# A change to a kernel

A Trainium2 kernel in raw Bass. Each change is traced through the code before it is run; then its result is given, and at the end why.

## The inputs

From the reference program:

~~~python
D_MODEL = 1024
BATCH = 1
SEQ = 256
DEPTH = 1
N_META = 16
D_MIX = D_MODEL
D_HYENA = D_MIX // 2
D_HGRN = D_MIX - D_HYENA
HYENA_ORDER = 2
SHORT_CONV = 3
FILTER_EMB = 33
FILTER_BANDS = (FILTER_EMB - 1) // 2
FILTER_HIDDEN = 64
DECAY_TARGET = 1e-2
FAST_DECAY_PCT = 0.3
SLOW_DECAY_PCT = 1.5
HGRN_HEAD_DIM = 128
HGRN_HEADS = D_HGRN // HGRN_HEAD_DIM
CHUNK = 64
N_GROUPS = 8
EXPERTS_PER_GROUP = 8
N_EXPERTS = N_GROUPS * EXPERTS_PER_GROUP
TOP_K = 2
D_EXPERT = D_MODEL // 2
MOE_BLOCK = 128
D_HYENA_PROJ = (HYENA_ORDER + 1) * D_HYENA
D_HGRN_PROJ = 5 * D_HGRN
D_IN_PROJ = D_HYENA_PROJ + D_HGRN_PROJ
EPS = 1e-6
DEPTH_2 = 2
N_MEM = 256
N_BRANCH = 5
BRANCH_WIDTH = D_MODEL // 2
N_HEADS = 4
HEAD_DIM = BRANCH_WIDTH // N_HEADS
SB_BLOCK = 128
GMLP_BLOCK = 128
GM_GROUPS = 4
CONV_WIDTH = 4
ROPE_BASE = 10000.0
_first_inputs = second_inputs
_narrow_inputs = second_inputs
_drawn_inputs = setup_inputs
def setup_inputs(seed=0):
    out = dict(first_inputs(seed))
    for name, value in second_inputs(seed + 1).items():
        if name != "x":
            out[name + "_2"] = value
    return out
def setup_inputs(seed=0):
    import zlib
    import numpy as np
    out = dict(_drawn_inputs(seed))
    spreads = {}
    factors = {'lb_bwd': 4.615,
     'b_fgate_2': 26.088,
     'hgrn_norm': 3.975,
     'filt_freq': 3.375,
     'hyena_norm': 2.772,
     'norm_ffn': 3.011}
    for name, (base, spread) in spreads.items():
        noise = np.random.default_rng([zlib.crc32(name.encode()), seed]).standard_normal(out[name].shape)
        drawn = base * np.exp(spread * noise) if base else spread * noise
        out[name] = jnp.asarray(drawn.astype(out[name].dtype))
    for name, factor in factors.items():
        out[name] = (out[name] * factor).astype(out[name].dtype)
    return out
~~~

## The kernel

This version passes the check below. Parts that the changes do not touch are left out, as marked.

~~~python
import math
from contextlib import ExitStack
import numpy as np
import concourse.bass as bass
from concourse import mybir
F32 = mybir.dt.float32
I32 = mybir.dt.int32
ALU = mybir.AluOpType
ACT = mybir.ActivationFunctionType
AX = mybir.AxisListType.X
P = 128
D = 1024
KD = D // P
SEQ = 256
META = 16
T = META + SEQ
HALF = D // 2
HY = 3 * HALF // P
HG = 5 * HALF // P
CH = 64
NCH = 4
CHH = T // NCH
MIDH = CHH // 2
assert NCH * CHH == T
NF = T
TW = [P, P, T - 2 * P]
NE, NG, EPG = 64, 8, 8
CAP = 32
GRP = 4
# ... lines 30 to 32 left out
NH, HD = 4, 128
NC2 = SEQ // CH
NBR = 5
# ... lines 36 to 42 left out
BIG = 1e30
SCALE = HD ** -0.5
# ... lines 45 to 53 stand in the diff
               ("ml_v",), ("ml_o",), ("ml_z",), ("rt_q", "rt_k"), ("rt_v",), ("gm_u",), ("rt_z", "gm_z")]
MEM_GROUPS = (("mem_k",), ("mem_v",))
ON_TOKENS = ("mem_v", "sb_v", "ml_v", "rt_v", "gm_v")
MERGE_ORDER = (4, 0, 1, 3, 2)
SHARED_W = 28300
class Pack:
    def __init__(self):
        self.parts, self.at, self.n = [], {}, 0
# ... lines 62 to 65 left out
        self.at[name] = (self.n, a.shape[1])
# ... lines 67 to 74 left out
def shape_constants():
# ... lines 76 to 90 left out
    half = HD // 2
# ... lines 92 to 106 left out
    earlier = np.zeros((P, SEQ))
# ... lines 108 to 111 left out
    for at, kt, qs in ((0, 0, np.arange(SEQ)), (SEQ, 1, np.arange(P, SEQ))):
# ... lines 113 to 167 left out
class Chain:
    def __init__(self, eng, sem):
        self.eng, self.sem, self.base, self.n = eng, sem, 0, 0
    def tick(self, ins):
        self.n += 1
        ins.then_inc(self.sem, 1)
    def link(self, ins):
        self.tick(ins)
        self.eng.wait_ge(self.sem, self.base + self.n)
# ... lines 177 to 180 left out
class Layout:
    def __init__(self, arena, at=0):
        self.arena, self.at = arena, at
    def take(self, *dims):
        n = int(np.prod(dims))
        v = self.arena[:, self.at:self.at + n]
        self.at += n
        if len(dims) == 2:
            v = v.rearrange("p (a b) -> p a b", b=dims[1])
        elif len(dims) == 3:
            v = v.rearrange("p (a b c) -> p a b c", b=dims[1], c=dims[2])
        return v
def norm_squares(act, src, squares, done):
    act.activation(squares, src, ACT.Square).then_inc(done, 1)
def norm_sum(pe, ones, squares, n, out, done):
    for k in range(n):
        last = pe.matmul(out, ones, squares[:, k, :], start=(k == 0), stop=(k == n - 1))
    last.then_inc(done, 1)
def norm_rstd(act, chain, out, total, width, eps, done):
    chain.link(act.activation(out, total, ACT.Ln, bias=eps, scale=1.0 / width))
    act.activation(out, out, ACT.Exp, scale=-0.5).then_inc(done, 1)
def build_program(nc, d, spot):
    with ExitStack() as ctx:
        named = {}
        def sem(name):
            if name not in named:
                named[name] = nc.alloc_semaphore(name)
            return named[name]
        ring = ctx.enter_context(nc.sbuf_tensor("ring", [P, RING, WSLOT], F32))
        arena = ctx.enter_context(nc.sbuf_tensor("arena", [P, SHARED_W], F32))
        rounds = ctx.enter_context(nc.sbuf_tensor("rounds", [P, 2], I32))
        pos_i = ctx.enter_context(nc.sbuf_tensor("pos_i", [P, SEQ], I32))
        ps = ctx.enter_context(nc.psum_tensor("ps", [P, 8, 512], F32))
# ... lines 214 to 217 left out
        lb = lay.take(2, 3, 4)
        h = lay.take(KD, T)
        a = lay.take(KD, T)
        rstd = lay.take(T)
# ... lines 222 to 225 left out
        def C(name, rows=P):
            at, w = spot["shape"][name]
            return const[0:rows, at:at + w]
        def P1(name, i=None, rows=P):
            at, w = spot["first"][name]
            return param1[0:rows, at:at + w] if i is None else param1[0:rows, at + i:at + i + 1]
        ident, ones, eps = C("ident"), C("ones"), C("eps")
        m1 = Layout(arena, free_at)
        four = m1.take(4, 3, NF)
        cosm, sinm, icos, isin = (four[:, j] for j in range(4))
# ... lines 236 to 242 stand in the diff
        sig = m2.take(2, T)
        assert m2.at <= 2 * WSLOT
        def xr(v):
            return v.rearrange("p a b -> p (a b)")
# ... lines 247 to 293 left out
        ly.at = kept_at
        rt_q, rt_k, rt_v = ly.take(4, SEQ), ly.take(4, SEQ), ly.take(2, HALF)
        ly.at = kept_at + 2 * KD * SEQ
# ... lines 297 to 352 left out
        JEXP_AT = {"sb_z": (0, 1), "xa_z": (4, 1), "ml_z": (8, 1), "rt_z": (12, 2), "gm_z": (13, 2)}
# ... lines 354 to 394 left out
                def strip(name, s, lhs=an):
                    u = plan.unit_at[name]
                    if s == 0:
                        unit_in(u)
                    t = unit_slot(u).rearrange("p (s k m) -> p s k m", s=4, k=KD)
                    j = job(name, s)
                    evacuated(pe, j - 2)
                    for k in range(KD):
                        if (name, s) == ("sb_q", 0):
                            w("pre_n", KD, k + 1)
                        last = pe.matmul(ps[:, j % 2, 0:SEQ], t[:, s, k, :], lhs[:, k, :], start=(k == 0), stop=(k == KD - 1))
                    last.then_inc(sem("job"), 1)
# ... lines 407 to 630 left out
                def take(name, i, dst, scale=None):
                    j = job(name, i)
                    job_done(act, j)
                    src = ps[:, j % 2, :] if name in ON_TOKENS else ps[:, j % 2, 0:SEQ]
                    if name == "sb_v":
                        scale = pre_col[:, i:i + 1]
                    ins = act.copy(dst, src) if scale is None else act.mul(dst, src, scale)
                    ins.then_inc(sem(f"job_out{j % 2}"), 1)
# ... lines 639 to 756 left out
                def head_rstd(tag, at):
                    w(f"{tag}_var", 1, 1)
                    link(act.activation(xr(hn_r), ps[:, at:at + 2, :].rearrange("p a b -> p (a b)"), ACT.Ln, bias=eps))
                    act.activation(xr(hn_r), xr(hn_r), ACT.Exp, scale=-0.5).then_inc(sem(f"{tag}_r"), 1)
# ... lines 761 to 791 left out
        def layers_dve(dve):
# ... lines 793 to 795 left out
            for plan in plans:
# ... lines 797 to 968 left out
                def head_scale(src, tag, y, done):
                    w(f"{tag}_r", 1, 1)
                    link(dve.tensor_tensor(xr(src), xr(src), xr(hn_r), ALU.mult))
                    dve.tensor_tensor(xr(y), xr(y), xr(src), ALU.mult).then_inc(sem(done), 1)
# ... lines 973 to 1021 left out
                for i in range(1, KD):
                    w("post_sq", KD, i + 1)
                    ins = dve.tensor_tensor(post_sq[:, 0, :], post_sq[:, 0, :], post_sq[:, i, :], ALU.add)
# ... lines 1025 to 1035 left out
        spectra = m1.take(3, 4, HALF)
        assert m1.at <= SHARED_W, m1.at
        m4 = Layout(filt.rearrange("p a b c -> p (a b c)"))
        zt = m4.take(3, HALF)
# ... lines 1040 to 1056 stand in the diff
        pick = e1.take(2, NE)
        slot_of = e1.take(2, NE)
# ... lines 1059 to 1078 left out
        def job_evacuated(eng, j):
            eng.wait_ge(sem(f"strip_out{j % 2}"), j // 2 + 1)
        def strip_at(j):
            return ps[:, j % 2, 0:T]
        @block.sync
        def _(sp):
            sp.dma_start(xr(h), d["h"]).then_inc(sem("in_h"), 16)
            sp.dma_start(const, d["const"]).then_inc(sem("in_const"), 16)
            sp.dma_start(param1, d["param1"]).then_inc(sem("in_param1"), 16)
# ... lines 1088 to 1097 stand in the diff
                if u == 1:
                    sp.dma_start(pos_i[:, :], d["positions"].partition_broadcast(P)).then_inc(sem("in_pos"), 16)
                    for l in range(LAYERS):
                        sp.dma_start(param2[:, l * w_param2:(l + 1) * w_param2], d["param2"][l]).then_inc(sem("in_param2"), 16)
# ... lines 1102 to 1119 left out
            for u in range(RING2):
                sp.wait_ge(sem("unit_free"), n_rounds * (NGRP * 12) + (SLOT2[u] - 2) % RING + 1)
# ... lines 1122 to 1135 stand in the diff
            norm_sum(pe, ones, a, KD, ps[:, 3, 0:T], sem("ss_mix"))
# ... lines 1137 to 1147 stand in the diff
            for tt in range(3):
                for c in range(4):
                    if n >= 4:
                        pe.wait_ge(sem("filt"), n - 3)
# ... lines 1152 to 1159 stand in the diff
            for o in range(2):
                for part, basis in ((0, cosm), (1, sinm)):
                    for ft in range(3):
                        if n >= 4:
                            pe.wait_ge(sem("spectrum"), n - 3)
                        else:
                            pe.wait_ge(sem("filt"), 12)
                        for tt in range(3):
                            last = pe.matmul(ps[0:TW[ft], 4 + n % 4, :], basis[0:TW[tt], tt, ft * P:ft * P + TW[ft]],
# ... lines 1169 to 1176 stand in the diff
                    pe.wait_ge(sem("z"), 4 * (o + 1))
# ... lines 1178 to 1187 stand in the diff
                    pe.wait_ge(sem("zt"), 3 * (o + 1))
                    if 3 * o + ft >= 1:
                        pe.wait_ge(sem("yf"), 3 * o + ft)
                    for part, basis in ((0, cosm), (1, sinm)):
                        for tt in range(3):
                            last = pe.matmul(ps[0:TW[ft], 4 + part, :], basis[0:TW[tt], tt, ft * P:ft * P + TW[ft]],
                                             zt[0:TW[tt], tt, :], start=(tt == 0), stop=(tt == 2))
                    last.then_inc(sem("uf_ps"), 1)
# ... lines 1196 to 1225 stand in the diff
                out = 1
                pe.wait_ge(sem("scan_in"), it + 1)
                if it >= 1:
                    pe.wait_ge(sem("scores"), it)
                    pe.wait_ge(sem("keys_t"), it)
                if it == 0:
                    pe.wait_ge(sem("vt"), NCH)
                for c in range(NCH):
                    last = pe.matmul(ps[0:CHH, 6, c * CHH:(c + 1) * CHH], f_kk[:, b, c * CHH:(c + 1) * CHH],
                                     f_q[:, b, c * CHH:(c + 1) * CHH], start=(c == 0), stop=(c == NCH - 1), skip_group_check=True)
                last.then_inc(sem("scores_ps"), 1)
                for i in range(NCH - 1):
# ... lines 1238 to 1282 stand in the diff
            pe.sem_inc(sem("unit_free"), 2)
            norm_sum(pe, ones, a[:, :, 0:SEQ], KD, ps[:, 2, 0:SEQ], sem("ss_ffn"))
# ... lines 1285 to 1363 left out
        def _(act):
            ac = Chain(act, sem("act_chain"))
            act.preload_act_table_set(LN_EXP)
            act.wait_ge(sem("in_h"), 16)
            norm_squares(act, xr(h), xr(a), sem("sq_mix"))
            act.wait_ge(sem("in_const"), 16)
            act.wait_ge(sem("ss_mix"), 1)
# ... lines 1371 to 1448 stand in the diff
            norm_rstd(act, ac, hn_mem, ps[:, 4, 0:SEQ], D, eps, sem("rstd_mem"))
            act.wait_ge(sem("ss_ffn"), 1)
            norm_rstd(act, ac, rstd[:, 0:SEQ], ps[:, 2, 0:SEQ], D, eps, sem("rstd_ffn"))
# ... lines 1452 to 1477 left out
        def _(dve):
            vc = Chain(dve, sem("dve_chain"))
            link, tick = vc.link, vc.tick
# ... lines 1481 to 1487 stand in the diff
                link(dve.scalar_tensor_tensor(y, src[:, 1:T + 1], P1("conv_w", HY + j), y, ALU.mult, ALU.add))
                dve.scalar_tensor_tensor(y, src[:, 2:T + 2], P1("conv_w", 2 * HY + j), y, ALU.mult, ALU.add).then_inc(sem("convolved"), 1)
                if j < 4:
                    dve.wait_ge(sem("convolved"), j + 1)
                    dve.nop().then_inc(sem("z"), 1)
# ... lines 1493 to 1517 left out
            for rows, tiles in ((P, slice(0, 2)), (TW[2], slice(2, 3))):
                fwd = filt[0:rows, tiles, 0:2, :].rearrange("p t o n -> p t (o n)")
                bwd = filt[0:rows, tiles, 2:4, :].rearrange("p t o n -> p t (o n)")
# ... lines 1521 to 1541 left out
            dve.tensor_tensor(lb[:, :, 0, :], raw[:, :, 1, :], raw[:, :, 0, :], ALU.subtract).then_inc(sem("lb_diff"), 1)
            dve.wait_ge(sem("lb_exp"), 1)
            link(dve.tensor_scalar(lb[:, :, 1, :], lb[:, :, 0, :], 1.0, None, ALU.add))
            link(dve.reciprocal(lb[:, :, 0, :], lb[:, :, 1, :]))
# ... lines 1546 to 1571 stand in the diff
                    dve.wait_ge(sem("uf_ps"), n + 1)
                    uc, us = ps[0:w, 4, :], ps[0:w, 5, :]
                    kc, ks = spectra[0:w, ft, 2 * o, :], spectra[0:w, ft, 2 * o + 1, :]
# ... lines 1575 to 1577 left out
                        dve.wait_ge(sem("spectrum"), 12)
# ... lines 1579 to 1585 left out
                    dve.tensor_tensor(ys, ys, t2, ALU.add).then_inc(sem("yf"), 1)
                    dve.wait_ge(sem("yf"), n + 1)
                else:
# ... lines 1589 to 1667 stand in the diff
                dve.scalar_tensor_tensor(an[:, k, :], x_tok[:, k, :], P1("norm_ffn", k), rstd[:, 0:SEQ], ALU.mult, ALU.mult).then_inc(sem("normed_ffn"), 1)
# ... lines 1669 to 1700 left out
            def spread(out, per_expert):
                for tt in range(2):
                    ins = dve.tensor_tensor(out[:, tt, :].rearrange("p (g e) -> p g e", g=NG), g_hot[:, tt, :].unsqueeze(2).to_broadcast([P, NG, EPG]),
# ... lines 1704 to 1803 left out
    out["w_first"] = np.concatenate([units(strips(a["w_in"][0])), units(strips(a["w_out"][0]))])
# ... lines 1805 to 1830 left out
        gate = strips(w_in[:, mg:]).reshape(NBR, KD, P, KD * P)
# ... lines 1832 to 1860 left out
~~~

## The check

Each version is built for the chip and then run in the instruction-level simulator with its race detector on. The run must end, and the outputs must be finite and agree with the reference within bounds. A version can fail by a data race, a semaphore race, a deadlock, NaN or inf, wrong values, a read of memory that it has not written, or a refusal by the build. The simulator fills memory that was never written with NaN and refuses most reads of bytes that still belong to an earlier tile.

## Change 1, to the kernel above

~~~diff
--- before.py
+++ after.py
@@ -45,9 +45,14 @@
 WSLOT = 4096
 LN_EXP = "natural_log_exp_and_others"
 RING = 6
-RING1 = 4
-LEAD = 8
-HEAD_BANKS = (2, 3, 5, 7)
+SLOT1 = (1, 2, 0)
+UNIT_ORDER = (0, 1, 3, 4, 5, 6, 2, 7, 8, 9)
+LEAD, WOVEN, STRIPS = 8, 24, 32
+BETWEEN = (("conv", 8), ("strip", 25), ("conv", 9), ("strip", 26), ("conv", 10), ("strip", 27), ("conv", 11), ("strip", 28),
+           ("conv", 12), ("strip", 29), ("conv", 13), ("conv", 14), ("conv", 15), ("strip", 30), ("strip", 31), ("", 0))
+BACK_BANK = (2, 4, 5, 2)
+TURN_BANK = (2, 4, 5)
+HEAD_SUMS = ((3, 0), (3, 1), (2, 1), (6, 0))
 RING2 = 3
 SLOT2 = (2, 0, 1)
 UNIT_GROUPS = [("gm_v",), ("sb_v",), ("sb_q",), ("sb_k",), ("mem_k",), ("sb_z", "xa_q"), ("mem_v",), ("xa_z",), ("ml_q", "ml_k"),
@@ -236,7 +241,7 @@
         conv = m1.take(HY, T)
         hg = m1.take(HG, T)
         assert m1.at <= SHARED_W, m1.at
-        scratch = ring[:, RING1:RING, :].rearrange("p a b -> p (a b)")
+        scratch = ring[:, RING - 2:RING, :].rearrange("p a b -> p (a b)")
         m2 = Layout(scratch)
         filt = m2.take(3, 4, HALF)
         padded = m2.take(4, T + 2)
@@ -1040,17 +1045,20 @@
         yf = m4.take(3, 2, HALF)
         prod = m4.take(2, HALF)
         assert m4.at <= 3 * 4 * HALF
-        m5 = Layout(ring[:, RING1 - 2:RING1, :].rearrange("p a b -> p (a b)"))
+        m5 = Layout(ring[:, RING - 3, :])
         f_rel, f_cum, f_q, f_kk = (m5.take(2, T) for _ in range(4))
         kd_t = m5.take(NCH - 1, P)
-        vt = m5.take(NCH, HALF)
-        assert m5.at <= 2 * WSLOT
-        m6 = Layout(scratch, m4.at)
-        sc_m = m6.take(2, T)
-        states = m6.take(2, (NCH - 1) * P)
-        decay = m6.take(2, NCH - 1)
-        head_sq, hyena_sq = a[:, 0:4, :], a[:, 4:8, :]
-        assert m6.at <= 2 * WSLOT
+        sc_m = m5.take(2, T)
+        states = m5.take(2, (NCH - 1) * P)
+        decay = m5.take(2, NCH - 1)
+        assert m5.at <= WSLOT
+        vt = [m1.take(HALF) for _ in range(NCH - 1)] + [m4.take(HALF)]
+        assert m1.at <= SHARED_W and m4.at <= 3 * 4 * HALF
+        head_sq, hyena_sq = (spectra[:, i, 0:2, :].rearrange("p a b -> p (a b)").rearrange("p (a b) -> p a b", b=SEQ) for i in range(2))
+        def strip_of(n):
+            return 4 * UNIT_ORDER[n // 4] + n % 4
+        def late_evacuated(eng, n):
+            eng.wait_ge(sem("late_out"), n - WOVEN + 1 if n < WOVEN + 4 else 4 + 2 * (n - WOVEN - 3))
         e1 = Layout(arena, free_at)
         xn = e1.take(2, D)
         logits = e1.take(2, NG + NE)
@@ -1088,10 +1096,10 @@
             sp.dma_start(feat[0:33, 0:T], d["features"][0:33, 0:T]).then_inc(sem("in_feat"), 16)
             sp.dma_start(fw1[0:33, :], d["filt_w1"]).then_inc(sem("in_feat"), 16)
             sp.dma_start(fw2[0:64, :], d["filt_w2"]).then_inc(sem("in_feat"), 16)
-            for u in range(10):
-                if u >= RING1:
-                    sp.wait_ge(sem("strip"), 4 * (u - RING1 + 1))
-                sp.dma_start(ring[:, u % RING1, :], d["w_first"][u]).then_inc(sem(f"w1_in{u % RING1}"), 16)
+            for u, unit in enumerate(UNIT_ORDER):
+                if u >= 3:
+                    sp.wait_ge(sem("strip"), 4 * (u - 2))
+                sp.dma_start(ring[:, SLOT1[u % 3], :], d["w_first"][unit]).then_inc(sem(f"w1_in{u % 3}"), 16)
                 if u == 0:
                     sp.dma_start(fw3[0:64, :, :], d["filt_w3"].rearrange("k (a b) -> k a b", b=HALF)).then_inc(sem("in_w3"), 16)
                     sp.dma_start(xr(window), d["features"][:, T:T + 3 * HALF]).then_inc(sem("in_w3"), 16)
@@ -1122,14 +1130,22 @@
                 layer_unit(sp, u)
         @block.tensor
         def _(pe):
-            def strip(j, unit, s, rhs, n):
-                if j % 4 == 0:
-                    pe.wait_ge(sem(f"w1_in{unit % RING1}"), 16 * (unit // RING1 + 1))
-                if j >= 2:
-                    job_evacuated(pe, j - 2)
-                w = ring[:, unit % RING1, :].rearrange("p (s k m) -> p s k m", s=4, k=KD)
+            def weights(n):
+                if n % 4 == 0:
+                    pe.wait_ge(sem(f"w1_in{n // 4 % 3}"), 16 * (n // 12 + 1))
+                return ring[:, SLOT1[n // 4 % 3], :].rearrange("p (s k m) -> p s k m", s=4, k=KD)[:, n % 4]
+            def strip(n):
+                w = weights(n)
+                if n < WOVEN:
+                    if n >= 2:
+                        job_evacuated(pe, n - 2)
+                    out = strip_at(n)
+                else:
+                    if n > WOVEN:
+                        late_evacuated(pe, n - 1)
+                    out = ps[:, 3, 0:T]
                 for k in range(KD):
-                    last = pe.matmul(ps[:, j % 2, 0:n], w[:, s, k, :], rhs(k), start=(k == 0), stop=(k == KD - 1))
+                    last = pe.matmul(out, w[:, k, :], a[:, k, :], start=(k == 0), stop=(k == KD - 1))
                 last.then_inc(sem("strip"), 1)
             pe.wait_ge(sem("sq_mix"), 1)
             pe.wait_ge(sem("in_const"), 16)
@@ -1137,11 +1153,11 @@
             pe.wait_ge(sem("in_feat"), 48)
             pe.matmul(ps[0:64, 2, 0:T], fw1[0:33, :], zT[0:33, :], start=True, stop=True).then_inc(sem("hid"), 1)
             pe.wait_ge(sem("normed_mix"), KD)
-            strip(0, 0, 0, lambda k: a[:, k, :], T)
+            strip(0)
             pe.wait_ge(sem("hid_act"), 1)
             pe.matmul(ps[0:64, 2, 0:T], fw2[0:64, :], hid[0:64, :], start=True, stop=True).then_inc(sem("hid"), 1)
-            for j in range(1, 4):
-                strip(j, j // 4, j % 4, lambda k: a[:, k, :], T)
+            for n in range(1, 4):
+                strip(n)
             pe.wait_ge(sem("hid_act"), 2)
             pe.wait_ge(sem("in_w3"), 32)
             n = 0
@@ -1152,8 +1168,8 @@
                     pe.matmul(ps[0:TW[tt], 4 + n % 4, :], hid[0:64, tt * P:tt * P + TW[tt]], fw3[0:64, c, :],
                               start=True, stop=True).then_inc(sem("filt_ps"), 1)
                     n += 1
-            for j in range(4, LEAD):
-                strip(j, j // 4, j % 4, lambda k: a[:, k, :], T)
+            for n in range(4, LEAD):
+                strip(n)
             pe.wait_ge(sem("in_four"), 16)
             pe.wait_ge(sem("filt_sd"), 4)
             n = 0
@@ -1169,8 +1185,6 @@
                                              filt[0:TW[tt], tt, 2 * part + o, :], start=(tt == 0), stop=(tt == 2))
                         last.then_inc(sem("spectrum_ps"), 1)
                         n += 1
-            for j in range(LEAD, HY + HG):
-                strip(j, j // 4, j % 4, lambda k: a[:, k, :], T)
             def conv_stage(n):
                 o, k = n // 8, n % 8
                 if k == 0:
@@ -1178,10 +1192,8 @@
                     if o == 0:
                         pe.wait_ge(sem("spectrum"), 12)
                     for tt in range(3):
-                        if tt == 2:
-                            pe.wait_ge(sem("zt"), 3 * o + 1)
                         for c in range(4):
-                            last = pe.transpose(ps[0:TW[tt], 2 + tt % 2, c * P:(c + 1) * P], conv[:, c, tt * P:tt * P + TW[tt]], ident)
+                            last = pe.transpose(ps[0:TW[tt], TURN_BANK[tt], c * P:(c + 1) * P], conv[:, c, tt * P:tt * P + TW[tt]], ident)
                         last.then_inc(sem("zt_ps"), 1)
                 elif k < 4:
                     ft = k - 1
@@ -1196,30 +1208,40 @@
                 else:
                     c = k - 4
                     pe.wait_ge(sem("yf"), 3 * (o + 1))
-                    if c >= 2:
-                        pe.wait_ge(sem("z"), 4 * (o + 1) + c - 1)
+                    if c == 3:
+                        pe.wait_ge(sem("z"), 4 * (o + 1) + 1)
                     for ft in range(3):
                         for part, basis in ((0, icos), (1, isin)):
-                            last = pe.matmul(ps[:, 2 + c % 2, 0:T], yf[0:TW[ft], ft, part, c * P:(c + 1) * P],
+                            last = pe.matmul(ps[:, BACK_BANK[c], 0:T], yf[0:TW[ft], ft, part, c * P:(c + 1) * P],
                                              basis[0:TW[ft], ft, :], start=(ft == 0 and part == 0), stop=(ft == 2 and part == 1))
                     last.then_inc(sem("conv_ps"), 1)
+            for n in range(LEAD, WOVEN):
+                strip(n)
+                if n % 2:
+                    conv_stage((n - LEAD) // 2)
+            strip(WOVEN)
             for c in range(NCH):
-                job_evacuated(pe, 26)
-                job_evacuated(pe, 27)
+                job_evacuated(pe, WOVEN - 2)
+                job_evacuated(pe, WOVEN - 1)
                 if c >= 2:
                     pe.wait_ge(sem("vt"), c - 1)
-                elif c == 0:
-                    pe.wait_ge(sem("spectrum"), 12)
                 for hd in range(NH):
                     last = pe.transpose(ps[0:CHH, 6 + c % 2, hd * P:(hd + 1) * P], hg[:, 12 + hd, c * CHH:(c + 1) * CHH], ident)
                 last.then_inc(sem("vt_ps"), 1)
-            for n in range(3):
-                conv_stage(n)
             def head_sum(hd):
+                bank, half = HEAD_SUMS[hd]
                 pe.wait_ge(sem("sq_head"), hd + 1)
-                pe.matmul(ps[:, HEAD_BANKS[hd], 0:T], ones, head_sq[:, hd, :], start=True, stop=True).then_inc(sem("ss_head"), 1)
-            job_evacuated(pe, HY + HG - 2)
-            job_evacuated(pe, HY + HG - 1)
+                pe.matmul(ps[:, bank, half * SEQ:(half + 1) * SEQ], ones, head_sq[:, hd, :], start=True, stop=True).then_inc(sem("ss_head"), 1)
+            def between(it, i):
+                kind, n = BETWEEN[2 * it + i]
+                if kind == "conv":
+                    conv_stage(n)
+                elif kind == "strip":
+                    if n == 30:
+                        pe.wait_ge(sem("rstd_head"), 2)
+                    strip(n)
+            def mixed(k):
+                return conv[:, k, META:T] if k < 4 else hg[:, k - 4, META:T]
             for it in range(2 * NH):
                 hd, bwd = it // 2, it % 2
                 b = it % 2
@@ -1238,45 +1260,56 @@
                     c = i + bwd
                     last = pe.transpose(ps[0:CHH, 7, i * P:(i + 1) * P], f_kk[:, b, c * CHH:(c + 1) * CHH], ident)
                 last.then_inc(sem("keys_ps"), 1)
-                if 3 * it + 3 < 16:
-                    conv_stage(3 * it + 3)
+                between(it, 0)
                 pe.wait_ge(sem("keys_t"), it + 1)
                 if it >= 1:
                     pe.wait_ge(sem("state"), it)
                 for i in range(NCH - 1):
                     c = i + bwd
-                    last = pe.matmul(ps[:, 0, i * P:(i + 1) * P], kd_t[0:CHH, i, :], vt[0:CHH, c, hd * P:(hd + 1) * P],
+                    last = pe.matmul(ps[:, 0, i * P:(i + 1) * P], kd_t[0:CHH, i, :], vt[c][0:CHH, hd * P:(hd + 1) * P],
                                      start=(i == 0), stop=(i == NCH - 2), skip_group_check=True)
                 last.then_inc(sem("state_ps"), 1)
-                if 3 * it + 4 < 16:
-                    conv_stage(3 * it + 4)
+                between(it, 1)
+                if it == 2 * NH - 1:
+                    pe.wait_ge(sem("sq_hy"), 1)
+                    norm_sum(pe, ones, hyena_sq, 4, ps[:, 2, 0:SEQ], sem("ss_hy"))
+                    head_sum(2)
                 pe.wait_ge(sem("scores"), it + 1)
                 pe.wait_ge(sem("state"), it + 1)
                 if hd >= 1 and not bwd:
                     pe.wait_ge(sem("head"), hd)
                 for c in range(NCH):
-                    last = pe.matmul(ps[:, out, c * CHH:(c + 1) * CHH], vt[0:CHH, c, hd * P:(hd + 1) * P],
+                    last = pe.matmul(ps[:, out, c * CHH:(c + 1) * CHH], vt[c][0:CHH, hd * P:(hd + 1) * P],
                                      sc_m[0:CHH, b, c * CHH:(c + 1) * CHH], start=(c == 0 and not bwd), stop=False, skip_group_check=True)
                     if c != (NCH - 1 if bwd else 0):
                         i = c if bwd else c - 1
                         last = pe.matmul(ps[:, out, c * CHH:(c + 1) * CHH], states[:, b, i * P:(i + 1) * P],
                                          f_q[:, b, c * CHH:(c + 1) * CHH], start=False, stop=False, skip_group_check=True)
                 last.then_inc(sem("scan_ps"), 1)
-                if 3 * it + 5 < 16:
-                    conv_stage(3 * it + 5)
-                if it == 6:
-                    pe.wait_ge(sem("sq_hy"), 1)
-                    norm_sum(pe, ones, hyena_sq, 4, ps[:, 4, 0:T], sem("ss_hy"))
+                if it == 5:
+                    late_evacuated(pe, 29)
                     head_sum(0)
                     head_sum(1)
-                if it == 7:
-                    head_sum(2)
-            head_sum(NH - 1)
+            w_out = [weights(STRIPS + n) for n in range(KD)]
+            pe.wait_ge(sem("mixed_hy"), 4)
+            pe.wait_ge(sem("mixed_hg"), NH - 1)
+            for n in range(4):
+                for k in range(KD - 1):
+                    pe.matmul(ps[:, 4 + n // 2, n % 2 * SEQ:(n % 2 + 1) * SEQ], w_out[n][:, k, :], mixed(k),
+                              start=(k == 0 and n % 2 == 0), stop=False, skip_group_check=True)
+                if n == 0:
+                    head_sum(NH - 1)
             pe.wait_ge(sem("mixed_hg"), NH)
-            pe.wait_ge(sem("mixed_hy"), NH)
             pe.sem_inc(sem("unit_free"), 4)
-            for j in range(HY + HG, HY + HG + KD):
-                strip(j, j // 4, j % 4, lambda k: conv[:, k, META:T] if k < 4 else hg[:, k - 4, META:T], SEQ)
+            for n in range(4):
+                pe.matmul(ps[:, 4 + n // 2, n % 2 * SEQ:(n % 2 + 1) * SEQ], w_out[n][:, KD - 1, :], mixed(KD - 1),
+                          start=False, stop=(n % 2 == 1), skip_group_check=True).then_inc(sem("strip"), 1)
+            for n in range(4, KD):
+                if n >= 6:
+                    job_evacuated(pe, WOVEN + n - 2)
+                for k in range(KD):
+                    last = pe.matmul(ps[:, n % 2, 0:SEQ], w_out[n][:, k, :], mixed(k), start=(k == 0), stop=(k == KD - 1))
+                last.then_inc(sem("strip"), 1)
             pe.wait_ge(sem("sq_mem"), 1)
             norm_sum(pe, ones, mem_sq, KD, ps[:, 4, 0:SEQ], sem("ss_mem"))
             pe.wait_ge(sem("sq_ffn"), 1)
@@ -1371,78 +1404,109 @@
             norm_rstd(act, ac, rstd, ps[:, 3, 0:T], D, eps, sem("rstd_mix"))
             act.wait_ge(sem("hid_arg"), 1)
             act.activation(hid[0:64, :], hid[0:64, :], ACT.Sin).then_inc(sem("hid_act"), 1)
-            for j in range(HY + HG):
+            def log_forget(it):
+                hd, bwd, b = it // 2, it % 2, it % 2
+                act.activation(f_rel[:, b, :], hg[:, 4 + 4 * bwd + hd, :], ACT.Ln, bias=lb[:, bwd, 0, hd:hd + 1],
+                               scale=lb[:, bwd, 1, hd:hd + 1]).then_inc(sem("log_f"), 1)
+            def scan_exp(it):
+                b = it % 2
+                act.wait_ge(sem("cum"), it + 1)
+                act.activation(f_q[:, b, :], f_rel[:, b, :], ACT.Exp).then_inc(sem("scan_exp"), 1)
+                act.activation(f_kk[:, b, :], f_rel[:, b, :], ACT.Exp, scale=-1.0).then_inc(sem("scan_exp"), 1)
+                act.activation(decay[:, b, :], decay[:, b, :], ACT.Exp).then_inc(sem("scan_exp"), 1)
+            for n in range(WOVEN + 1):
+                j = strip_of(n)
                 if j == 1:
                     act.wait_ge(sem("hid_arg"), 2)
                     act.activation(hid[0:64, :], hid[0:64, :], ACT.Sin).then_inc(sem("hid_act"), 1)
-                if j == LEAD:
-                    for n in range(12):
-                        o, part, ft = n // 6, n // 3 % 2, n % 3
-                        act.wait_ge(sem("spectrum_ps"), n + 1)
-                        act.copy(spectra[0:TW[ft], ft, 2 * o + part, :], ps[0:TW[ft], 4 + n % 4, :]).then_inc(sem("spectrum"), 1)
+                if n == 20:
+                    act.wait_ge(sem("strip_out0"), 7)
+                    log_forget(0)
+                if n == 21:
+                    scan_exp(0)
+                if n == LEAD:
+                    for i in range(12):
+                        o, part, ft = i // 6, i // 3 % 2, i % 3
+                        act.wait_ge(sem("spectrum_ps"), i + 1)
+                        act.copy(spectra[0:TW[ft], ft, 2 * o + part, :], ps[0:TW[ft], 4 + i % 4, :]).then_inc(sem("spectrum"), 1)
                     act.wait_ge(sem("rope_arg"), 1)
                     act.activation(xr(rope), xr(rope), ACT.Sin).then_inc(sem("rope"), 1)
                     act.preload_act_table_set(LN_EXP)
                     act.wait_ge(sem("lb_diff"), 1)
                     act.activation(lb[:, :, 0, :], lb[:, :, 0, :], ACT.Exp).then_inc(sem("lb_exp"), 1)
-                act.wait_ge(sem("strip"), j + 1)
-                if j < HY:
+                act.wait_ge(sem("strip"), n + 1)
+                if n == WOVEN:
+                    act.wait_ge(sem("convolved"), 5)
+                    act.copy(padded[:, j % 4, 1:T + 1], ps[:, 3, 0:T]).then_inc(sem("late_out"), 1)
+                elif j < HY:
                     if j == 0:
                         act.wait_ge(sem("edges"), 1)
                     if j >= 4:
                         act.wait_ge(sem("convolved"), j - 3)
-                    act.copy(padded[:, j % 4, 1:T + 1], strip_at(j)).then_inc(sem(f"strip_out{j % 2}"), 1)
+                    act.copy(padded[:, j % 4, 1:T + 1], strip_at(n)).then_inc(sem(f"strip_out{n % 2}"), 1)
                 elif 24 <= j < 28:
-                    act.copy(hg[:, j - HY, :], strip_at(j)).then_inc(sem(f"strip_out{j % 2}"), 1)
+                    act.copy(hg[:, j - HY, :], strip_at(n)).then_inc(sem(f"strip_out{n % 2}"), 1)
                 else:
-                    act.activation(sig[:, j % 2, :], strip_at(j), ACT.Exp, scale=-1.0).then_inc(sem("strip_exp"), 1)
+                    act.activation(sig[:, n % 2, :], strip_at(n), ACT.Exp, scale=-1.0).then_inc(sem("strip_exp"), 1)
             for c in range(NCH):
                 act.wait_ge(sem("vt_ps"), c + 1)
-                act.copy(vt[0:CHH, c, :], ps[0:CHH, 6 + c % 2, :]).then_inc(sem("vt"), 1)
+                act.copy(vt[c][0:CHH, :], ps[0:CHH, 6 + c % 2, :]).then_inc(sem("vt"), 1)
             def head_squares(hd):
                 act.wait_ge(sem("head"), hd + 1)
-                act.activation(head_sq[:, hd, :], hg[:, 4 + hd, :], ACT.Square).then_inc(sem("sq_head"), 1)
+                act.activation(head_sq[:, hd, :], hg[:, 4 + hd, META:T], ACT.Square).then_inc(sem("sq_head"), 1)
             def head_rstd(hd):
                 act.wait_ge(sem("ss_head"), hd + 1)
-                norm_rstd(act, ac, head_sq[:, hd, :], ps[:, HEAD_BANKS[hd], 0:T], P, eps, sem("rstd_head"))
-            act.wait_ge(sem("strip_out0"), (HY + HG) // 2)
-            act.wait_ge(sem("strip_out1"), (HY + HG) // 2)
-            for step in range(2 * NH + 1):
-                new, old, b = step, step - 1, step % 2
-                if new < 2 * NH:
-                    hd, bwd = new // 2, new % 2
-                    act.activation(f_rel[:, b, :], hg[:, 4 + 4 * bwd + hd, :], ACT.Ln, bias=lb[:, bwd, 0, hd:hd + 1],
-                                   scale=lb[:, bwd, 1, hd:hd + 1]).then_inc(sem("log_f"), 1)
-                if old >= 0:
-                    act.wait_ge(sem("keys_ps"), old + 1)
-                    if old >= 1:
-                        act.wait_ge(sem("state_ps"), old)
-                    act.copy(xr(kd_t[0:CHH]), ps[0:CHH, 7, 0:(NCH - 1) * P]).then_inc(sem("keys_t"), 1)
-                if step == 8:
-                    act.wait_ge(sem("ss_hy"), 1)
-                    norm_rstd(act, ac, rstd, ps[:, 4, 0:T], HALF, eps, sem("rstd_hy"))
+                bank, half = HEAD_SUMS[hd]
+                norm_rstd(act, ac, head_sq[:, hd, :], ps[:, bank, half * SEQ:(half + 1) * SEQ], P, eps, sem("rstd_head"))
+            def between(it, i):
+                kind, n = BETWEEN[2 * it + i]
+                if kind != "strip":
+                    return
+                j = strip_of(n)
+                act.wait_ge(sem("strip"), n + 1)
+                if j < HY:
+                    act.wait_ge(sem("convolved"), j - 3)
+                    act.copy(padded[:, j % 4, 1:T + 1], ps[:, 3, 0:T]).then_inc(sem("late_out"), 1)
+                else:
+                    c = j - 28
+                    if c >= 2:
+                        act.wait_ge(sem("gate"), c - 1)
+                    act.activation(sig[:, c % 2, :], ps[:, 3, 0:T], ACT.Exp, scale=-1.0).then_inc(sem("late_out"), 1)
+                    act.copy(hg[:, 16 + c, :], ps[:, 3, 0:T]).then_inc(sem("late_out"), 1)
+            act.wait_ge(sem("strip_out0"), WOVEN // 2)
+            act.wait_ge(sem("strip_out1"), WOVEN // 2)
+            for it in range(2 * NH):
+                if it < 2 * NH - 1:
+                    log_forget(it + 1)
+                act.wait_ge(sem("keys_ps"), it + 1)
+                if it >= 1:
+                    act.wait_ge(sem("state_ps"), it)
+                act.copy(xr(kd_t[0:CHH]), ps[0:CHH, 7, 0:(NCH - 1) * P]).then_inc(sem("keys_t"), 1)
+                between(it, 0)
+                if it < 2 * NH - 1:
+                    scan_exp(it + 1)
+                if it in (2, 4, 6):
+                    head_squares(it // 2 - 1)
+                if it == 6:
+                    act.wait_ge(sem("ss_head"), 2)
                     head_rstd(0)
                     head_rstd(1)
-                if new < 2 * NH:
-                    act.wait_ge(sem("cum"), new + 1)
-                    act.activation(f_q[:, b, :], f_rel[:, b, :], ACT.Exp).then_inc(sem("scan_exp"), 1)
-                    act.activation(f_kk[:, b, :], f_rel[:, b, :], ACT.Exp, scale=-1.0).then_inc(sem("scan_exp"), 1)
-                    act.activation(decay[:, b, :], decay[:, b, :], ACT.Exp).then_inc(sem("scan_exp"), 1)
-                if new % 2 and new >= 3:
-                    head_squares(new // 2 - 1)
-                if new == 6:
                     act.wait_ge(sem("z"), 12)
-                    act.activation(hyena_sq, conv[:, 0:4, :], ACT.Square).then_inc(sem("sq_hy"), 1)
+                    act.activation(hyena_sq, conv[:, 0:4, META:T], ACT.Square).then_inc(sem("sq_hy"), 1)
+                between(it, 1)
+            act.wait_ge(sem("ss_head"), 3)
+            act.wait_ge(sem("ss_hy"), 1)
+            norm_rstd(act, ac, rstd[:, 0:SEQ], ps[:, 2, 0:SEQ], HALF, eps, sem("rstd_hy"))
+            head_rstd(2)
             head_squares(NH - 1)
-            head_rstd(NH - 2)
             head_rstd(NH - 1)
             act.wait_ge(sem("mixed_hg"), NH)
             act.wait_ge(sem("mixed_hy"), NH)
             act.dma_start(xr(mem_t0), d["mem"]).then_inc(sem("in_mem"), 16)
             act.wait_ge(sem("in_mem"), 16)
             norm_squares(act, mem_t0, mem_sq, sem("sq_mem"))
-            act.wait_ge(sem("strip_out0"), 20)
-            act.wait_ge(sem("strip_out1"), 20)
+            act.wait_ge(sem("strip_out0"), 16)
+            act.wait_ge(sem("strip_out1"), 16)
             act.dma_start(xr(router), d["router"]).then_inc(sem("in_router"), 16)
             norm_squares(act, x_tok, an, sem("sq_ffn"))
             act.wait_ge(sem("ss_mem"), 1)
@@ -1481,7 +1545,10 @@
             dve.memset(padded[:, :, 0:1], 0.0)
             dve.memset(padded[:, :, T + 1:T + 2], 0.0).then_inc(sem("edges"), 1)
             def short_conv(j):
-                job_evacuated(dve, j)
+                if j < LEAD:
+                    job_evacuated(dve, j)
+                else:
+                    late_evacuated(dve, WOVEN + j - LEAD)
                 src = padded[:, j % 4, :]
                 y = conv[:, j, :]
                 link(dve.tensor_scalar(y, src[:, 0:T], P1("conv_w", j), P1("conv_b", j), ALU.mult, ALU.add))
@@ -1546,26 +1613,12 @@
             tick(dve.tensor_scalar(lb[:, :, 1, :], lb[:, :, 0, :], -1.0, 1.0, ALU.mult, ALU.add))
             link(dve.tensor_scalar(lb[:, :, 2, :], lb[:, :, 0, :], -1.0, None, ALU.add))
             dve.wait_ge(sem("filt_ps"), 12)
-            for j in range(LEAD, HY + HG):
-                if j < HY:
-                    short_conv(j)
-                elif not 24 <= j < 28:
-                    dve.wait_ge(sem("strip_exp"), j - HY + 1 - (4 if j >= 28 else 0))
-                    e = sig[:, j % 2, :]
-                    y = hg[:, j - HY, :]
-                    link(dve.tensor_scalar(e, e, 1.0, None, ALU.add))
-                    out = sem(f"strip_out{j % 2}")
-                    if 16 <= j < 24:
-                        dve.reciprocal(y, e).then_inc(out, 1)
-                    else:
-                        link(dve.reciprocal(e, e))
-                        dve.tensor_tensor(y, strip_at(j), e, ALU.mult).then_inc(out, 1)
             def conv_stage(n):
                 o, k = n // 8, n % 8
                 if k == 0:
                     for tt in range(3):
                         dve.wait_ge(sem("zt_ps"), 3 * o + tt + 1)
-                        dve.tensor_copy(zt[0:TW[tt], tt, :], ps[0:TW[tt], 2 + tt % 2, :]).then_inc(sem("zt"), 1)
+                        dve.tensor_copy(zt[0:TW[tt], tt, :], ps[0:TW[tt], TURN_BANK[tt], :]).then_inc(sem("zt"), 1)
                 elif k < 4:
                     ft = k - 1
                     n, w = 3 * o + ft, TW[ft]
@@ -1589,79 +1642,115 @@
                     c = k - 4
                     z = conv[:, c, :]
                     dve.wait_ge(sem("conv_ps"), 4 * o + c + 1)
-                    link(dve.scalar_tensor_tensor(z, z, P1("skip", 4 * o + c), ps[:, 2 + c % 2, 0:T], ALU.mult, ALU.add))
+                    dve.wait_ge(sem("convolved"), 4 * (o + 1) + c + 1)
+                    link(dve.scalar_tensor_tensor(z, z, P1("skip", 4 * o + c), ps[:, BACK_BANK[c], 0:T], ALU.mult, ALU.add))
                     dve.tensor_tensor(z, z, conv[:, 4 * (o + 1) + c, :], ALU.mult).then_inc(sem("z"), 1)
+            def gate_strip(n):
+                j = strip_of(n)
+                dve.wait_ge(sem("strip_exp"), n - LEAD + 1)
+                e = sig[:, n % 2, :]
+                y = hg[:, j - HY, :]
+                link(dve.tensor_scalar(e, e, 1.0, None, ALU.add))
+                out = sem(f"strip_out{n % 2}")
+                if 16 <= j < 24:
+                    dve.reciprocal(y, e).then_inc(out, 1)
+                else:
+                    link(dve.reciprocal(e, e))
+                    dve.tensor_tensor(y, strip_at(n), e, ALU.mult).then_inc(out, 1)
+            def decays(it):
+                bwd, b = it % 2, it % 2
+                dve.wait_ge(sem("log_f"), it + 1)
+                if it >= 2:
+                    dve.wait_ge(sem("scan_ps"), it - 1)
+                order = slice(None, None, -1) if bwd else slice(None)
+                cum, rel = f_cum[:, b, :], f_rel[:, b, :]
+                link(dve.tensor_tensor_scan(cum[:, order], C("run"), rel[:, order], 0.0, ALU.mult, ALU.add))
+                c3, r3 = cum.rearrange("p (c t) -> p c t", t=CHH), rel.rearrange("p (c t) -> p c t", t=CHH)
+                mid_at, end_at = (CHH - 1 - MIDH, 0) if bwd else (MIDH, CHH - 1)
+                link(dve.tensor_tensor(r3, c3, c3[:, :, mid_at:mid_at + 1].to_broadcast([P, NCH, CHH]), ALU.subtract))
+                from_chunk, to_chunk = (slice(1, NCH), slice(0, NCH - 1)) if bwd else (slice(0, NCH - 1), slice(1, NCH))
+                dve.tensor_tensor(decay[:, b, :], r3[:, from_chunk, end_at], c3[:, to_chunk, mid_at], ALU.add).then_inc(sem("cum"), 1)
+            def scan_inputs(it):
+                hd, bwd, b = it // 2, it % 2, it % 2
+                dve.wait_ge(sem("scan_exp"), 3 * it + 3)
+                tick(dve.scalar_tensor_tensor(f_q[:, b, :], hg[:, hd, :], lb[:, bwd, 2, hd:hd + 1], f_q[:, b, :], ALU.mult, ALU.mult))
+                dve.scalar_tensor_tensor(f_kk[:, b, :], hg[:, 4 + 4 * bwd + hd, :], -1.0, f_kk[:, b, :], ALU.add, ALU.mult).then_inc(sem("scan_in"), 1)
+            for n in range(LEAD, WOVEN):
+                if n < 20:
+                    gate_strip(n)
+                if n == 20:
+                    decays(0)
+                if n == 22:
+                    scan_inputs(0)
+                if n % 2:
+                    conv_stage((n - LEAD) // 2)
             def save_head(it):
                 hd = it // 2
                 dve.wait_ge(sem("scan_ps"), it + 1)
                 dve.tensor_copy(hg[:, 4 + hd, :], ps[:, 1, 0:T]).then_inc(sem("head"), 1)
             def head_scale(hd):
                 dve.wait_ge(sem("rstd_head"), hd + 1)
-                o = hg[:, 4 + hd, :]
+                o = hg[:, 4 + hd, META:T]
                 link(dve.scalar_tensor_tensor(o, o, P1("hgrn_norm", hd), head_sq[:, hd, :], ALU.mult, ALU.mult))
-                dve.tensor_tensor(hg[:, hd, :], o, hg[:, 16 + hd, :], ALU.mult).then_inc(sem("mixed_hg"), 1)
-            for step in range(2 * NH + 1):
-                new, old = step, step - 1
-                if new < 2 * NH:
-                    hd, bwd, b = new // 2, new % 2, new % 2
-                    if new >= 2:
-                        dve.wait_ge(sem("scan_ps"), new - 1)
-                        if bwd:
-                            save_head(new - 2)
-                if old >= 0:
-                    dve.wait_ge(sem("scores_ps"), old + 1)
-                    mask = C("anticausal" if old % 2 else "causal", CHH).unsqueeze(1).to_broadcast([CHH, NCH, CHH])
-                    dve.tensor_tensor(sc_m[0:CHH, old % 2, :].rearrange("p (c t) -> p c t", t=CHH), ps[0:CHH, 6, 0:T].rearrange("p (c t) -> p c t", t=CHH),
-                                      mask, ALU.mult).then_inc(sem("scores"), 1)
-                if new < 2 * NH:
-                    dve.wait_ge(sem("log_f"), new + 1)
-                    order = slice(None, None, -1) if bwd else slice(None)
-                    cum, rel = f_cum[:, b, :], f_rel[:, b, :]
-                    link(dve.tensor_tensor_scan(cum[:, order], C("run"), rel[:, order], 0.0, ALU.mult, ALU.add))
-                    c3, r3 = cum.rearrange("p (c t) -> p c t", t=CHH), rel.rearrange("p (c t) -> p c t", t=CHH)
-                    mid_at, end_at = (CHH - 1 - MIDH, 0) if bwd else (MIDH, CHH - 1)
-                    link(dve.tensor_tensor(r3, c3, c3[:, :, mid_at:mid_at + 1].to_broadcast([P, NCH, CHH]), ALU.subtract))
-                    from_chunk, to_chunk = (slice(1, NCH), slice(0, NCH - 1)) if bwd else (slice(0, NCH - 1), slice(1, NCH))
-                    dve.tensor_tensor(decay[:, b, :], r3[:, from_chunk, end_at], c3[:, to_chunk, mid_at], ALU.add).then_inc(sem("cum"), 1)
-                if 3 * step < 16:
-                    conv_stage(3 * step)
-                if old >= 0:
-                    dve.wait_ge(sem("state_ps"), old + 1)
-                    st = states[:, old % 2, :].rearrange("p (c n) -> p c n", n=P)
-                    u = ps[:, 0, :].rearrange("p (c n) -> p c n", n=P)
-                    dec = decay[:, old % 2, :]
-                    chunks = range(NCH - 2, -1, -1) if old % 2 else range(NCH - 1)
-                    for n, i in enumerate(chunks):
-                        if n == 0:
-                            link(dve.tensor_scalar(st[:, i, :], u[:, i, :], dec[:, i:i + 1], None, ALU.mult))
+                dve.tensor_tensor(hg[:, hd, META:T], o, hg[:, 16 + hd, META:T], ALU.mult).then_inc(sem("mixed_hg"), 1)
+            def between(it, i):
+                kind, n = BETWEEN[2 * it + i]
+                if kind == "conv":
+                    conv_stage(n)
+                elif kind == "strip" and strip_of(n) < HY:
+                    short_conv(strip_of(n))
+                elif kind == "strip":
+                    late_evacuated(dve, n)
+                    c = strip_of(n) - 28
+                    e = sig[:, c % 2, :]
+                    link(dve.tensor_scalar(e, e, 1.0, None, ALU.add))
+                    link(dve.reciprocal(e, e))
+                    dve.tensor_tensor(hg[:, 16 + c, :], hg[:, 16 + c, :], e, ALU.mult).then_inc(sem("gate"), 1)
+            short_conv(LEAD)
+            for it in range(2 * NH):
+                b = it % 2
+                dve.wait_ge(sem("scores_ps"), it + 1)
+                mask = C("anticausal" if it % 2 else "causal", CHH).unsqueeze(1).to_broadcast([CHH, NCH, CHH])
+                dve.tensor_tensor(sc_m[0:CHH, b, :].rearrange("p (c t) -> p c t", t=CHH), ps[0:CHH, 6, 0:T].rearrange("p (c t) -> p c t", t=CHH),
+                                  mask, ALU.mult).then_inc(sem("scores"), 1)
+                if it in (2, 4, 6):
+                    save_head(it - 1)
+                if it < 2 * NH - 1:
+                    decays(it + 1)
+                between(it, 0)
+                dve.wait_ge(sem("state_ps"), it + 1)
+                st = states[:, b, :].rearrange("p (c n) -> p c n", n=P)
+                u = ps[:, 0, :].rearrange("p (c n) -> p c n", n=P)
+                dec = decay[:, b, :]
+                chunks = range(NCH - 2, -1, -1) if it % 2 else range(NCH - 1)
+                for n, i in enumerate(chunks):
+                    if n == 0:
+                        link(dve.tensor_scalar(st[:, i, :], u[:, i, :], dec[:, i:i + 1], None, ALU.mult))
+                    else:
+                        link(dve.tensor_tensor(st[:, i, :], st[:, chunks[n - 1], :], u[:, i, :], ALU.add))
+                        ins = dve.tensor_scalar(st[:, i, :], st[:, i, :], dec[:, i:i + 1], None, ALU.mult)
+                        if n < NCH - 2:
+                            link(ins)
                         else:
-                            link(dve.tensor_tensor(st[:, i, :], st[:, chunks[n - 1], :], u[:, i, :], ALU.add))
-                            ins = dve.tensor_scalar(st[:, i, :], st[:, i, :], dec[:, i:i + 1], None, ALU.mult)
-                            if n < NCH - 2:
-                                link(ins)
-                            else:
-                                ins.then_inc(sem("state"), 1)
-                if 3 * step + 1 < 16:
-                    conv_stage(3 * step + 1)
-                if new < 2 * NH:
-                    dve.wait_ge(sem("scan_exp"), 3 * new + 3)
-                    tick(dve.scalar_tensor_tensor(f_q[:, b, :], hg[:, hd, :], lb[:, bwd, 2, hd:hd + 1], f_q[:, b, :], ALU.mult, ALU.mult))
-                    dve.scalar_tensor_tensor(f_kk[:, b, :], hg[:, 4 + 4 * bwd + hd, :], -1.0, f_kk[:, b, :], ALU.add, ALU.mult).then_inc(sem("scan_in"), 1)
-                if 3 * step + 2 < 16:
-                    conv_stage(3 * step + 2)
+                            ins.then_inc(sem("state"), 1)
+                if it < 2 * NH - 1:
+                    scan_inputs(it + 1)
+                between(it, 1)
+                if it == 6:
+                    head_scale(0)
+                    head_scale(1)
+            dve.wait_ge(sem("gate"), NH)
             dve.wait_ge(sem("z"), 12)
             dve.wait_ge(sem("rstd_hy"), 1)
             for c in range(4):
-                dve.scalar_tensor_tensor(conv[:, c, :], conv[:, c, :], P1("hyena_norm", c), rstd, ALU.mult, ALU.mult).then_inc(sem("mixed_hy"), 1)
-            head_scale(0)
-            head_scale(1)
+                dve.scalar_tensor_tensor(conv[:, c, META:T], conv[:, c, META:T], P1("hyena_norm", c), rstd[:, 0:SEQ], ALU.mult, ALU.mult).then_inc(sem("mixed_hy"), 1)
             save_head(2 * NH - 1)
             head_scale(2)
             head_scale(NH - 1)
             for c in range(KD):
-                j = HY + HG + c
-                dve.wait_ge(sem("strip"), j + 1)
-                dve.tensor_tensor(h[:, c, META:T], h[:, c, META:T], ps[:, j % 2, 0:SEQ], ALU.add).then_inc(sem(f"strip_out{j % 2}"), 1)
+                dve.wait_ge(sem("strip"), STRIPS + ((c | 1) if c < 4 else c) + 1)
+                out = ps[:, 4 + c // 2, c % 2 * SEQ:(c % 2 + 1) * SEQ] if c < 4 else ps[:, c % 2, 0:SEQ]
+                dve.tensor_tensor(h[:, c, META:T], h[:, c, META:T], out, ALU.add).then_inc(sem(f"strip_out{c % 2}"), 1)
             dve.wait_ge(sem("ss_ffn"), 1)
             dve.wait_ge(sem("rstd_ffn"), 1)
             for k in range(KD):
~~~

### Trace

**Step 1. Hunks.**
- Constants: `SLOT1`, `UNIT_ORDER`, `BETWEEN`, bank tables.
- `scratch` stays on ring slots 4 and 5.
- m5 moves to slot 3 and gains `sc_m`, `states`, `decay`. `vt` is split over the arena and m4. `head_sq` and `hyena_sq` move into `spectra`.
- SP: new unit order, three slots, `w1_in0..2`.
- PE: `strip(n)`, strips 24-31 in bank 3, conv stages in banks 2, 4 and 5, woven scan, w_out in banks 4, 5, 0 and 1.
- ACT and DVE: the same weaving, new `late_out` and `gate`, explicit waits on `convolved`; final `strip_out` total 16.

**Step 2. Space.** m5 is 4·544 + 384 + 544 + 768 + 6 = 3878, under 4096. m4 is 1536 + 3072 + 1024 + 512 = 6144, exactly `3 * 4 * HALF`, so `vt[3]` ends where `padded` begins. From `four` onward m1 takes 3264 + 3264 + 5440 + 6144 + 1536 = 19648; `free_at` is in omitted lines, so the `SHARED_W` total cannot be formed. The ring and arena sizes are unchanged.

**Step 3. Weights.** Unit u waits `strip` ≥ 4(u-2). u=3 waits 4 (strips 0-3 have read its slot); u=6 waits 16; u=9 waits 28, and slot 1 held strips 24-27. PE waits `16 * (n // 12 + 1)`: n=32 gives `w1_in2` ≥ 48 (units 2, 5, 8); n=36 gives `w1_in0` ≥ 64 (0, 3, 6, 9). Each refill follows a use that waited on the previous fill, so counts do not mix. w_out stays in slots 0 and 1, so `sem_inc(unit_free, 4)` still frees slots 2-5. Their last users (strip 31, the scan, conv stage 15 reading `yf`, `sig`, `vt[3]`) precede `mixed_hg` ≥ 4.

**Step 4. Strip order.** n=8..11 are j=12..15, 12..19 are 16..23, 20..23 are 24..27, 24..27 are 8..11, 28..31 are 28..31. `gate_strip(8)` waits `strip_exp` ≥ 1 and n=19 waits 12; ACT gives exactly 12. Can exp overwrite `sig[n%2]` early? Strip n waits `strip_out` of n-2, which DVE raises with its last use of that half. `strip_out` passes from DVE to ACT at n=20, and strip 20 waits for count 10, which is n=18: ordered.

**Step 5. Early scan start.** At n=20 ACT waits `strip_out0` ≥ 7, which is n=12, j=16, hg[4]: the right strip. `lb` was written earlier on DVE and completed by its links. `decays(0)` needs `log_f` ≥ 1; `scan_exp(0)` at n=21 needs `cum` ≥ 1. DVE reaches `decays(0)` after conv stage 5, which PE issues before strip 20. Strip 23 waits on ACT's n=21 copy, and ACT waits only for that DVE work: no cycle.

**Step 6. Conv banks.** Odd n=9..23 run stages 0..7; `BETWEEN` runs 8..15. Transposes use banks 2, 4, 5. Stage 0 waits `spectrum` ≥ 12, and bank 2's hidden-layer result was consumed before `hid_act` 2. The forward matmuls in 4 and 5 wait `zt` 3 or 6. Back c=0 takes bank 2, c=1 and c=2 take 4 and 5 after `yf` 3(o+1), and c=3 retakes bank 2 after `z` ≥ 5 or 9, which is c=0's evacuation. Stage 8 waits `z` ≥ 8, so all three banks are drained. The removed `zt` wait is covered by three distinct banks.

**Step 7. Late strips.** Strip 24 enters bank 3, whose `ss_mix` was read before `normed_mix`. ACT copies to padded[0] after `convolved` ≥ 5, the reader j=4. `late_evacuated` asks 1, 2, 3, 4, then 6, 8, 10, 12; ACT raises one each for 24-27 and two each for 28-31. Short convs 9, 10, 11 run at it=0, 1, 2, before stage 12 at it=4, which also waits `convolved` ≥ 9. For gates, `sig[c%2]` is rewritten at c=2 after `gate` ≥ 1 and at c=3 after `gate` ≥ 2.

Does `head_scale(1)` at it=6 read hg[17] too early, with no wait on `gate` 2? The write was at it=4. Later DVE operations at it=5 are linked, and the Trainium skill's PSUM page calls the VectorE queue strict FIFO; its VectorE page says even one intervening operation removes the stale read. The scan's later links therefore stand between the write and this read.

**Step 8. Scan loop.** it=0: `scan_in` 1 came from n=22; PE makes scores and keys; ACT does `log_forget(1)`, `keys_t`, `scan_exp(1)` after `cum` 2; DVE does scores, `decays(1)`, stage 8, state, `scan_inputs(1)`. it=3: `decays(4)` waits `scan_ps` ≥ 3, so PE has read f_q[0] of pass 2 before ACT overwrites it. `sc_m[b]` and `states[b]` get the same cover from the previous trip. it=7 has no next pass on any engine. Banks 0 and 1 start after `job_evacuated` 22 and 23; 6 and 7 after `vt` ≥ 4.

**Step 9. Head sums.** At it=5 PE waits `late_out` 8 (strip 29), then writes both halves of bank 3. The second start clears written-bits, not data, as the Trainium skill's PSUM page states. ACT reads after `ss_head` ≥ 2; strip 30 waits `rstd_head` ≥ 2. Could that deadlock at it=6? ACT's `head_squares(2)` needs DVE's `save_head(5)` and `scan_ps` 6, already past; the two rstds precede its `z` 12 wait. Closed.

At it=7 bank 2 takes `ss_hy` and half 1 of `head_sum(2)`; ACT waits `ss_head` 3 and `ss_hy` before reading either. The spectra bytes used are the o=0 slices of tiles 0 and 1, last read at stages 1-2, long before it=2.

**Step 10. Output.** Only n=0 and n=2 start banks 4 and 5; n=1 and n=3 then find clear bits and overwrite. k=0..6 needs `mixed_hy` 4 and `mixed_hg` 3. `head_sum(3)` in bank 6 lies between, and its `sq_head` 4 depends on `save_head(7)`, which depends only on `scan_ps` 8 and on `mixed_hy`, fed by ACT's `rstd_hy`. No cycle. k=7 follows `mixed_hg` 4. DVE waits `strip` 34, 34, 36, 36, 37..40, so a bank is read when both halves are complete. n=6 waits `strip_out0` ≥ 15 and n=7 `strip_out1` ≥ 15: 12 plus three evacuations, exactly c=4 and c=5. The final 16 each matches ACT's wait. `ss_mem` reuses bank 4 after c=5 was evacuated.

**Step 11. Values.** Norms now cover META:T only, and `mixed(k)` reads only those columns. `a` stays intact through strip 31 because the squares left it. Gate order c=0..3 maps to hg[16..19]. Every operand keeps legal engines; VectorE has one PSUM input per operation.

**Step 12. Weighing.** No fault was found. What remains unseen is `free_at` and any temporary in the arena where `vt` now lies. The riskiest new access is strip 30 into bank 3 after the head sums, closed by `pe.wait_ge(sem("rstd_head"), 2)`. The forecast is that the version passes.

Verdict before the run: it passes the check (chance of passing: 86 in 100).

### Result

The version passed the check. It also gave the right result on a Trainium2 chip.

## Why change 1 passed

A near version failed with a data race:

~~~text
PsumBankConflict: PSUM bank conflict (core 0): DVE READ(ps) and the earlier PE WRITE(ps) both use PSUM bank 4, partitions 0-31, and nothing orders them: the earlier instruction is PE instruction #612 and engine DVE is only synchronized with PE instructions through #611.
Prior Instruction I-1047 :  PE Matmult out=[dt.float32@ps_set+2304:[[4096, 128], [1, 256]]] in=[dt.float32@arena_set+14986:[[28300, 128], [1, 256]], dt.float32@ring_set+1920:[[24576, 128], [1, 128]]] start_tensor_calc=False stop_tensor_calc=True tile_size=(128, 128) tile_position=(0, 0)  update:S[strip]++1
[cut]
~~~

From that version to this one:

~~~diff
--- before.py
+++ after.py
@@ -1749,5 +1749,5 @@
             head_scale(NH - 1)
             for c in range(KD):
-                dve.wait_ge(sem("strip"), STRIPS + c + 1)
+                dve.wait_ge(sem("strip"), STRIPS + ((c | 1) if c < 4 else c) + 1)
                 out = ps[:, 4 + c // 2, c % 2 * SEQ:(c % 2 + 1) * SEQ] if c < 4 else ps[:, c % 2, 0:SEQ]
                 dve.tensor_tensor(h[:, c, META:T], h[:, c, META:T], out, ALU.add).then_inc(sem(f"strip_out{c % 2}"), 1)
~~~

The weakest place is the output projection. Strips n=0 and n=1 share PSUM bank 4, and n=2 and n=3 share bank 5, as column halves. The last matmul of each strip raises `strip`.

In the near version DVE waited `STRIPS + c + 1`. For c=0 that is 33, so it read columns 0 to 255 while the n=1 matmul could still be writing columns 256 to 511. The message names that pair. The write is at `ps_set+2304` = 4·512 + 256, and its weights at `ring_set+1920` = 1024 + 7·128 are strip 1, k=7. DVE was synchronized only through PE #611, and #612 is that matmul.

`STRIPS + ((c | 1) if c < 4 else c) + 1` waits 34, 34, 36, 36, so both halves are finished before either is read. Strips 4 to 7 need no such step: they alternate banks 0 and 1, and n=6 and n=7 wait for the evacuations of c=4 and c=5.

The deciding rule is the skill's PSUM page, which the message applies: two engines on one bank and quadrant collide even at disjoint columns. By that page the near version could also raise the error on a chip (not run).

The trace in hindsight. Step 10 decided it: it recounted 34, 34, 36, 36 and drew that "a bank is read when both halves are complete".

One false step. Step 10 says `save_head(7)` "depends only on `scan_ps` 8 and on `mixed_hy`". Before it DVE also passes `dve.wait_ge(sem("gate"), NH)` and the `z` 12 wait. Both are met by earlier work, so no cycle follows.

Step 2 left the arena total open because `free_at` is left out. The near message closes it: `arena_set+14986` is `hg[3]` from META, which puts `free_at` at 7626, and 7626 + 19648 = 27274, under 28300. Step 12 ranked strip 30 riskiest, while the near failure lay in the bank pairs of step 10. The pass settles its doubt about temporaries under `vt` for the simulator.

To carry over. When a change packs two matmul outputs into the halves of one PSUM bank, check that the reader on another engine waits for the last write to that bank, not just to its own columns.
